# A change to a kernel

A Trainium2 kernel in Tile for eight cores. Each change is traced through the code before it is run; then its result is given, and at the end why.

## The inputs

From the reference program:

~~~python
D_MODEL = 1024
BATCH = 1
SEQ = 256
DEPTH = 2
CTX_LEN = 256
GRID_W = 64
ROPE_BASE = 10000.0
EPS = 1e-6
DA_HEADS = 4
DA_DIM = 64
DA_VDIM = 2 * DA_DIM
Q_BLOCK = 128
SW_HEADS = 8
SW_KV_HEADS = 2
SW_GROUP = SW_HEADS // SW_KV_HEADS
SW_DIM = 64
WINDOW = 128
RT_HEADS = 4
RT_KDIM = 64
RT_VDIM = 128
RT_CHUNK = 128
BRANCH_W = 512
N_BRANCH = 3
SPLIT_SIZES = (
    DA_HEADS * 2 * DA_DIM, DA_HEADS * 2 * DA_DIM, DA_HEADS * DA_VDIM,
    SW_HEADS * SW_DIM, SW_KV_HEADS * SW_DIM, SW_KV_HEADS * SW_DIM,
    RT_HEADS * RT_KDIM, RT_HEADS * RT_KDIM, RT_HEADS * RT_VDIM,
    RT_HEADS * RT_VDIM,
    N_BRANCH * D_MODEL,
)
D_IN = sum(SPLIT_SIZES)
N_EXPERTS = 16
N_GROUPS = 4
EXPERTS_PER_GROUP = N_EXPERTS // N_GROUPS
TOP_K = 2
D_EXPERT = 512
kernel_name = "hybrid_diffusion_trunk_diffattn_swa_retnet_groupmoe"
_drawn_inputs = setup_float32
def setup_float32(seed: int = 0) -> dict:
    key = jax.random.key(0)
    ks = jax.random.split(key, 24)
    nrm = lambda k, shape, s: jax.random.normal(k, shape, jnp.float32) * s
    L, D, E, F = DEPTH, D_MODEL, N_EXPERTS, D_EXPERT
    gamma_logit = jnp.log(2.0 ** (5.0 + jnp.arange(RT_HEADS, dtype=jnp.float32)) - 1.0)
    return {
        "x": nrm(ks[0], (BATCH, SEQ, D), 1.0),
        "c": nrm(ks[1], (BATCH, D), 1.0),
        "ctx": nrm(ks[2], (BATCH, CTX_LEN, D), 1.0),
        "c_ctx": nrm(ks[3], (D,), 1.0),
        "w_ada": nrm(ks[4], (L, D, 6 * D), 0.5 * D ** -0.5),
        "b_ada": nrm(ks[5], (L, 6 * D), 0.01),
        "norm_mix_g": 1.0 + nrm(ks[6], (L, D), 0.05),
        "norm_ffn_g": 1.0 + nrm(ks[7], (L, D), 0.05),
        "w_in": nrm(ks[8], (L, D, D_IN), D ** -0.5),
        "diff_lambda": nrm(ks[9], (L, 4, DA_DIM), 0.1),
        "diff_subln_g": 1.0 + nrm(ks[10], (L, DA_VDIM), 0.05),
        "swa_sink": nrm(ks[11], (L, SW_HEADS), 0.5),
        "ret_decay": gamma_logit + nrm(ks[12], (L, 2, RT_HEADS), 0.1),
        "ret_gn_g": 1.0 + nrm(ks[13], (L, RT_HEADS * RT_VDIM), 0.05),
        "w_branch": nrm(ks[14], (L, N_BRANCH, BRANCH_W, D), BRANCH_W ** -0.5),
        "w_out": nrm(ks[15], (L, D, D), D ** -0.5),
        "router_w": nrm(ks[16], (D, E), D ** -0.5),
        "router_b": nrm(ks[17], (E,), 0.01),
        "w_exp_gate": nrm(ks[18], (L, E, D, F), D ** -0.5),
        "w_exp_up": nrm(ks[19], (L, E, D, F), D ** -0.5),
        "w_exp_down": nrm(ks[20], (L, E, F, D), F ** -0.5),
        "final_g": 1.0 + nrm(ks[21], (D,), 0.05),
    }
def setup_float32(seed=0):
    import zlib
    import numpy as np
    out = dict(_drawn_inputs(seed))
    spreads = {}
    factors = {'swa_sink': 8.0}
    for name, (base, spread) in spreads.items():
        noise = np.random.default_rng([zlib.crc32(name.encode()), seed]).standard_normal(out[name].shape)
        drawn = base * np.exp(spread * noise) if base else spread * noise
        out[name] = jnp.asarray(drawn.astype(out[name].dtype))
    for name, factor in factors.items():
        out[name] = (out[name] * factor).astype(out[name].dtype)
    return out
def setup_inputs():
    return {k: jnp.asarray(v).astype(jnp.bfloat16) for k, v in setup_float32(0).items()}
~~~

## The kernel

This version passes the check below. Parts that the changes do not touch are left out, as marked.

~~~python
import math
import numpy as np
import ml_dtypes
from concourse import mybir, bass
BF = mybir.dt.bfloat16
F32 = mybir.dt.float32
ALU = mybir.AluOpType
AF = mybir.ActivationFunctionType
AX = mybir.AxisListType
G8 = [list(range(8))]
ALLC = ("core_a", "core_b", "hbm")
NBF = ml_dtypes.bfloat16
def input_shard_spec():
    return {
        "w_exp_gate": (None, ALLC, None, None),
        "w_exp_up": (None, ALLC, None, None),
        "w_exp_down": (None, ALLC, None, None),
        "w_out": (None, ALLC, None),
    }
def host_tables():
    t = {}
    eye = np.eye(128, dtype=np.float32)
# ... lines 23 to 29 left out
    slot = np.tile(np.arange(128, dtype=np.float32), (128, 1))
# ... lines 31 to 33 left out
    cols = np.tile(np.arange(64, dtype=np.float32), 4)
    ang = np.concatenate([rows[:, None] * inv, cols[:, None] * inv], axis=-1).astype(np.float32)
    cos = np.tile(np.cos(ang).T, (4, 1)).astype(np.float32)
    sin = np.tile(np.sin(ang).T, (4, 1)).astype(np.float32)
# ... lines 38 to 41 left out
    gp = np.tile(np.array([4, 3, 2, 1], np.float32), (128, 1))
# ... lines 43 to 78 left out
def kernel(tc, ins, outs):
    nc = tc.nc
    V, S, P, T, D = nc.vector, nc.scalar, nc.gpsimd, nc.tensor, nc.sync
    tabs = {k: nc.inline_tensor(np.ascontiguousarray(v), name="tb_" + k) for k, v in host_tables().items()}
    from contextlib import ExitStack
    with ExitStack() as es:
        es.enter_context(tc.manual_schedule(engines={mybir.EngineType.SP}))
        cp = es.enter_context(tc.sbuf_pool(name="cp", bufs=1))
        wp = es.enter_context(tc.sbuf_pool(name="wp", bufs=1))
        ap = es.enter_context(tc.sbuf_pool(name="ap", bufs=1))
        pp = es.enter_context(tc.psum_pool(name="pp", bufs=1))
        dp = es.enter_context(tc.tile_pool(name="dram", bufs=1, space=bass.MemoryType.DRAM))
        def big(shape, dt=F32):
            return pp.tile(shape, dt, name="big", tag="big", bufs=4)
        def trp(shape, dt=BF):
            return pp.tile(shape, dt, name="trp", tag="trp", bufs=2)
        def sm(shape):
            return pp.tile(shape, F32, name="sm", tag="sm", bufs=2)
# ... lines 97 to 101 left out
        def evac(out, in_, eng=None):
            _ev[0] ^= 1
            if eng == "v" or (eng is None and _ev[0]):
                V.tensor_copy(out, in_)
            else:
                S.activation(out, in_, AF.Copy)
# ... lines 108 to 111 left out
        DEP = mybir.DependencyInfo(mybir.DependencyClass.Sync, mybir.DependencyReason.DATA)
        ORD = mybir.DependencyInfo(mybir.DependencyClass.NoSync, mybir.DependencyReason.DATA)
        chain = []
        st8 = {}
        gate_ = [None, 0]
        def after(i, j):
            tc.add_manual_dep(i.ins, j.ins.name, ORD, reason="issue order")
        pfd = [6]
        def pf(out, in_):
            i = D.dma_start(out=out, in_=in_)
            if len(chain) >= pfd[0]:
                tc.add_manual_dep(i.ins, chain[-pfd[0]].ins.name, DEP, reason="bounded prefetch depth")
            if gate_[0] is not None:
                tc.add_manual_dep(i.ins, gate_[0].ins.name, DEP, reason="prefetch window")
                gate_[1] -= 1
                if gate_[1] == 0:
                    gate_[0] = None
            chain.append(i)
        def window(inst, depth):
            pfd[0] = depth
            gate_[0], gate_[1] = inst, depth
        def rsqrt(out, in_, n, eps, scale=1.0):
            x = ap.tile([128, 64], F32, name="nx", tag="nx", bufs=2)[:, 0:n]
            xh = ap.tile([128, 64], F32, name="nh", tag="nh", bufs=2)[:, 0:n]
            w = ap.tile([128, 64], F32, name="nw", tag="nw", bufs=2)[:, 0:n]
# ... lines 137 to 145 left out
        svA = cp.tile([32, 128], BF, name="svA")
        S.dma_start(out=svA[0:8, :], in_=ins["c"][0].rearrange("(k p) -> k p", p=128))
        S.dma_start(out=svA[8:16, :], in_=ins["c_ctx"][:].rearrange("(k p) -> k p", p=128))
        sp = cp.tile([128, 8], F32, name="sp")
        cb = cp.tile([128, 512], BF, name="cb")
        S.dma_start(out=cb[:], in_=tabs["cb"][:])
        s128 = sp[:, 4:5]
        ident, rot, tri, slot = cb[:, 0:128], cb[:, 128:256], cb[:, 256:384], cb[:, 384:512]
        def load_adaA(l):
            w = wp.tile([128, 8, 256], BF, name="wadaA", tag="wadaA", bufs=1)
            src = ins["w_ada"][l].rearrange("(k p) c -> p k c", p=128)[:, :, bass.ds(pid * 256, 256)]
            for k in range(0, 8, 4):
                pf(w[:, k:k + 4], src[:, k:k + 4])
            return w
        def load_adaB(l):
            w = wp.tile([128, 8, 512], BF, name="wadaB", tag="wadaB", bufs=1)
            src = ins["w_ada"][l].rearrange("(k p) c -> p k c", p=128)[:, :, bass.ds(pid * 512 + 2048, 512)]
            for k in range(0, 8, 2):
                pf(w[:, k:k + 2], src[:, k:k + 2])
            return w
# ... lines 166 to 168 left out
        xr = ap.tile([64, 1024], BF, name="xr", tag="h1")
        for z in range(2):
            D.dma_start(out=xr[32 * z:32 * z + 32, :], in_=ins["x" if z == 0 else "ctx"][0][bass.ds(pid * 32, 32), :])
        rdk = cp.tile([128, 4, 4], BF, name="rdk")
        D.dma_start(out=rdk[:], in_=ins["ret_decay"][:].rearrange("l f h -> (l f h)").unsqueeze(0).broadcast_to([128, 16]).rearrange("p (a h) -> p a h", h=4))
        D.dma_start(out=sp[:], in_=tabs["pf"][bass.ds(pid * 128, 128), :])
        es = ap.tile([64, 1152], BF, name="es", tag="vs")
        fgr = cp.tile([4, 256], BF, name="fgr")
        dl = ap.tile([128, 2, 4, 64], BF, name="dl", tag="cgs")
        snk = cp.tile([128, 2, 8], BF, name="snk")
        hgn = cp.tile([128, 2, 2, 128], BF, name="hgn")
        rwb = cp.tile([128, 8, 16], BF, name="rwb")
        rb = cp.tile([128, 16], BF, name="rb")
        def small_loads():
            D.dma_start(out=es[:], in_=tabs["es"][:])
            D.dma_start(out=fgr[:], in_=ins["final_g"][:].rearrange("(r f) -> r f", r=4))
            D.dma_start(out=dl[:].rearrange("p l a b -> p (l a b)"),
                        in_=ins["diff_lambda"][:].rearrange("l a b -> (l a b)").unsqueeze(0).broadcast_to([128, 512]))
            D.dma_start(out=snk[:].rearrange("p l h -> p (l h)"), in_=ins["swa_sink"][:].rearrange("l h -> (l h)").unsqueeze(0).broadcast_to([128, 16]))
            D.dma_start(out=hgn[:, 0].rearrange("p l f -> p (l f)"), in_=ins["diff_subln_g"][:].rearrange("l f -> (l f)").unsqueeze(0).broadcast_to([128, 256]))
            for l in range(2):
                D.dma_start(out=hgn[:, 1, l, :], in_=ins["ret_gn_g"][l:l + 1, bass.ds(hq * 128, 128)].broadcast_to([128, 128]))
            D.dma_start(out=rwb[:], in_=ins["router_w"][:].rearrange("(k p) e -> p k e", p=128))
            D.dma_start(out=rb[:], in_=ins["router_b"][:].unsqueeze(0).broadcast_to([128, 16]))
        sv = cp.tile([128, 128], BF, name="sv")
        V.memset(sv[:], 0.0)
        def load_win(l):
            src = ins["w_in"][l].rearrange("(k p) c -> p k c", p=128)
            wk = wp.tile([128, 8, 256], BF, name="wk", tag="wk", bufs=1)
            wq = wp.tile([128, 8, 320], BF, name="wq", tag="wq", bufs=1)
            wv = wp.tile([128, 8, 320], BF, name="wv", tag="wv", bufs=1)
            wc = wp.tile([128, 8, 128], BF, name="wc", tag="wc", bufs=1)
            wg = wp.tile([128, 8, 384], BF, name="wg", tag="wg", bufs=1)
            def ld(dst, off, n):
                h = 4 if n > 64 else 8
                for k in range(0, 8, h):
                    pf(dst[:, k:k + h], src[:, k:k + h, bass.ds(off, n)])
            ld(wk[:, :, 0:128], hq * 128 + 512, 128)
            ld(wk[:, :, 128:192], kvq * 64 + 2048, 64)
            ld(wk[:, :, 192:256], hq * 64 + 2560, 64)
            if l == 0:
                small_loads()
                D.dma_start(out=cr[:], in_=tabs["cr"][:])
                pfd[0] = 3
            ld(wq[:, :, 0:128], hq * 128, 128)
            ld(wq[:, :, 128:192], hq * 128 + 1536, 64)
            ld(wq[:, :, 192:256], hq * 64 + 2304, 64)
            ld(wq[:, :, 256:320], hq * 128 + 1600, 64)
            ld(wv[:, :, 0:128], hq * 128 + 1024, 128)
            ld(wv[:, :, 128:192], kvq * 64 + 2176, 64)
            ld(wv[:, :, 192:320], hq * 128 + 2816, 128)
            def rest():
                ld(wc[:], hq * 128 + 3328, 128)
                for b in range(3):
                    ld(wg[:, :, b * 128:(b + 1) * 128], pid * 128 + (3840 + b * 1024), 128)
            if l == 0:
                rope_tabs()
                st8["rest"] = rest
            else:
                rest()
            return wk, wq, wv, wc, wg
        def load_mid(l):
            wb = wp.tile([128, 3, 4, 128], BF, name="wb", tag="wb", bufs=1)
            wo = wp.tile([128, 1024], BF, name="wo", tag="wo", bufs=1)
            for b in range(3):
                pf(out=wb[:, b], in_=ins["w_branch"][l, b].rearrange("(k p) c -> p k c", p=128)[:, :, bass.ds(pid * 128, 128)])
            pf(out=wo[:], in_=ins["w_out"][l])
            return wb, wo
        def ld_exp(shape, src):
            t = wp.tile(shape, BF, name="we", tag="we", bufs=6)
            step = shape[1] // 4
            for k in range(0, shape[1], step):
                pf(t[:, k:k + step], src[:, k:k + step])
            return t
        def load_gu(l):
            r = []
            for e in range(2):
                a = ld_exp([128, 8, 512], ins["w_exp_gate"][l, e].rearrange("(k p) c -> p k c", p=128))
                b = ld_exp([128, 8, 512], ins["w_exp_up"][l, e].rearrange("(k p) c -> p k c", p=128))
                r.append((a, b))
            return r
        def load_dn(l):
            for e in range(2):
                ew[l][e] += (ld_exp([128, 4, 1024], ins["w_exp_down"][l, e].rearrange("(k p) c -> p k c", p=128)),)
        def vecs():
            for l in range(2):
                D.dma_start(out=sv[6 * l:6 * l + 2, :], in_=ins["b_ada"][l, bass.ds(pid * 256, 256)].rearrange("(i p) -> i p", p=128))
                D.dma_start(out=sv[6 * l + 2:6 * l + 6, :], in_=ins["b_ada"][l, bass.ds(pid * 512 + 2048, 512)].rearrange("(i p) -> i p", p=128))
                D.dma_start(out=sv[12 + 6 * l:14 + 6 * l, :], in_=ins["norm_mix_g"][l, bass.ds((pid % 4) * 256, 256)].rearrange("(i p) -> i p", p=128))
                D.dma_start(out=sv[14 + 6 * l:18 + 6 * l, :], in_=ins["norm_ffn_g"][l, bass.ds((pid % 2) * 512, 512)].rearrange("(i p) -> i p", p=128))
        cr = cp.tile([128, 512], F32, name="cr")
        cs = cr[:].rearrange("p (a b) -> p a b", a=2)
        sf = cp.tile([128, 256], F32, name="sf")
        csq = sf[:, 0:256].rearrange("p (a b) -> p a b", a=2)
        wmask = cp.tile([128, 256], BF, name="wmask")
        def rope_tabs():
            D.dma_start(out=sf[:], in_=tabs["sf"][bass.ds(sq * 128, 128), :])
            D.dma_start(out=wmask[:], in_=tabs["sb"][bass.ds(sq * 128, 128), :])
        win = [load_win(0), None]
        mid = [None, None]
        cf = cp.tile([128, 584], F32, name="cf")
        def loads2():
            st8["wB0"] = load_adaB(0)
            vecs()
            D.dma_start(out=cf[:], in_=tabs["cf"][:])
            st8["rest"]()
            mid[0] = load_mid(0)
            ew[0] = load_gu(0)
        ew = [None, None]
# ... lines 278 to 280 left out
        ones = cp.tile([128, 128], BF, name="ones")
# ... lines 282 to 284 left out
        svtA = cp.tile([128, 20], F32, name="svtA")
        V.tensor_copy(svtA[:], svpA[:, 0:20])
        tcd = cp.tile([128, 16], F32, name="tcd")
        S.activation(tcd[:], svtA[:, 0:16], AF.Tanh, scale=0.5)
        tc2 = cp.tile([128, 16], F32, name="tc2")
        P.tensor_scalar(tc2[:], tcd[:], 1.0, 0.5, ALU.add, ALU.mult)
        cnd = cp.tile([128, 16], F32, name="cnd")
        P.tensor_tensor(cnd[:], tc2[:], svtA[:, 0:16], ALU.mult)
        cond = cp.tile([128, 2, 2, 8], BF, name="cond")
        P.tensor_copy(cond[:, 0].rearrange("p a b -> p (a b)"), cnd[:])
        P.tensor_tensor(cond[:, 1].rearrange("p a b -> p (a b)"), cnd[:], cond[:, 0].rearrange("p a b -> p (a b)"), ALU.subtract)
        wd = [cp.tile([128, 4, 128], F32, name=f"wd{l}") for l in range(2)]
        dt = ap.tile([128, 2, 128], F32, name="dt", tag="snd0")
        P.iota(dt[:], [[-128, 2], [1, 128]], base=0, channel_multiplier=-1, allow_small_or_imprecise_dtypes=True)
        P.tensor_scalar(dt[:], dt[:], s128, None, ALU.add)
        dm = ap.tile([128, 2, 2, 128], BF, name="dm", tag="ho1")
        nd = ap.tile([128, 2, 2, 128], F32, name="nd", tag="snd1")
# ... lines 302 to 304 left out
        def decay_logs():
            rz = cp.tile([128, 4], F32, name="rz")
            V.tensor_copy(rz[:], rdk[:, :, bass.ds(vh, 1)].rearrange("p a h -> p (a h)"))
            ra = cp.tile([128, 4], F32, name="ra")
            S.activation(ra[:], rz[:], AF.Abs)
            S.activation(ra[:], ra[:], AF.Exp, scale=-1.0)
            y = cp.tile([128, 4], F32, name="ly")
            u = cp.tile([128, 4], F32, name="lu")
            V.tensor_scalar_add(u[:], ra[:], 1.0)
            V.tensor_scalar_mul(y[:], ra[:], 0.7)
            for it in range(2):
                ey = cp.tile([128, 4], F32, name=f"ey{it}")
                S.activation(ey[:], y[:], AF.Exp)
                n_, d_ = cp.tile([128, 4], F32, name=f"hn{it}"), cp.tile([128, 4], F32, name=f"hd{it}")
# ... lines 319 to 326 left out
        lg = cp.tile([128, 4], F32, name="lg")
        lg256 = cp.tile([128, 4], F32, name="lg256")
        nlg = cp.tile([128, 4], F32, name="nlg")
        decay_logs()
        def decay_consts():
            for l in range(2):
                t0 = ap.tile([128, 4, 128], F32, name="t0", tag="mt", bufs=2)
                t1 = ap.tile([128, 4, 128], F32, name="t1", tag="mu", bufs=1)
                f0, f1 = slice(2 * l, 2 * l + 1), slice(2 * l + 1, 2 * l + 2)
                S.activation(t0[:, 0:2], nd[:, 0], AF.Exp, scale=lg[:, f0])
                S.activation(t1[:, 0:2], nd[:, 1], AF.Exp, scale=lg[:, f1])
                S.activation(t0[:, 2:4], dt[:], AF.Exp, scale=lg[:, f0], bias=lg256[:, f0])
                S.activation(t1[:, 2:4], dt[:], AF.Exp, scale=nlg[:, f1], bias=lg256[:, f1])
                pool_(t0[:, 0:2], t0[:, 0:2], dm[:, 0], ALU.mult)
                P.tensor_tensor(t1[:, 0:2], t1[:, 0:2], dm[:, 1], ALU.mult)
                P.tensor_tensor(wd[l][:], t0[:], t1[:], ALU.add)
        modA = [cp.tile([128, 2, 8, 2], F32, name=f"modA{l}") for l in range(2)]
        modB = [cp.tile([128, 4, 8, 2], F32, name=f"modB{l}") for l in range(2)]
        dA1 = dp.tile([2, 2048], F32, name="dA1")
        dB = [dp.tile([2, 4096], F32, name=f"dB{l}") for l in range(2)]
        def exchange(dst, src, pat, kw, sizes=None):
            with tc.collective(replica_groups=G8, shared_outs=[dst], sems=1) as cc:
                i = cc.remote_dma_broadcast_einops(dst, src, remote_sem=cc.sems[0], sizes=sizes, **{kw: pat})
                w = cc.wait_inc(cc.sems[0], i, acquire=[dst])
            return w
        def exchange2(ds, ss, pat, kw, sizes=None):
            with tc.collective(replica_groups=G8, shared_outs=ds, sems=len(ds)) as cc:
                for n, (dst, src) in enumerate(zip(ds, ss)):
                    i = cc.remote_dma_broadcast_einops(dst, src, remote_sem=cc.sems[n], sizes=sizes, **{kw: pat})
                    w = cc.wait_inc(cc.sems[n], i, acquire=[dst])
            return w
        def ada_mm(w, nblk, first=None):
            pa = sm([128, nblk, 2, 2])
            for i in range(nblk):
                for k in range(8):
                    mm = T.matmul(pa[:, i], w[:, k, i * 128:(i + 1) * 128], cond[:, :, :, k], start=(k == 0), stop=(k == 7))
                    if first is not None:
                        after(mm, first)
            return pa
        def ada_fin(l, pa, nblk, bias, gain, iscol, dstt, dram, nm):
            bt = ap.tile([128, 2, nblk], F32, name=nm + "b", tag=nm + "b")
            V.tensor_scalar(bt[:, 0], bias, sp[:, iscol:iscol + 1], None, ALU.add)
            V.tensor_scalar(bt[:, 1], gain, sp[:, iscol:iscol + 1], sp[:, iscol + 1:iscol + 2], ALU.mult, ALU.add)
            mo = ap.tile([128, nblk, 2], F32, name=nm, tag=nm)
# ... lines 371 to 375 left out
            if dram is not None:
# ... lines 377 to 379 left out
                rows = ap.tile([4, 2, 128], F32, name="adar", tag="cgt")
# ... lines 381 to 388 left out
        natB = [None, None]
        def load_nat(l):
            nb = 2 - l
            n = wp.tile([128, nb, 4, 256], F32, name="natB", tag="natB", bufs=1)
            src = dB[l][0:nb, :].rearrange("z (m r f) -> r z m f", m=4, r=4)
            for a in range(2):
                for r in range(4):
                    D.dma_start(out=n[a * 64 + r * 16:a * 64 + r * 16 + 16].rearrange("p z m f -> p (z m) f"),
                                in_=src[r].rearrange("z m f -> (z m) f").unsqueeze(0).broadcast_to([16, 4 * nb, 256]))
            natB[l] = n
        def load_natA():
            n = wp.tile([128, 2, 2, 256], F32, name="natA", tag="natA", bufs=1)
            src = dA1[:].rearrange("z (m r f) -> r z m f", m=2, r=4)
            for a in range(2):
                for r in range(4):
                    D.dma_start(out=n[a * 64 + r * 16:a * 64 + r * 16 + 16].rearrange("p z m f -> p (z m) f"),
                                in_=src[r].rearrange("z m f -> (z m) f").unsqueeze(0).broadcast_to([16, 4, 256]))
            return n
        anchor = {}
        def gather_hT(hTs):
            h = [ap.tile([128, 8, 256], BF, name=f"h{z}", tag=f"h{z}") for z in range(2)]
            anchor["h1"] = exchange2([x[:].rearrange("p k (r i) -> p k r i", r=8) for x in h], hTs, "R p k i -> S p k R i", "repeat")
            return h
# ... lines 412 to 416 left out
        x2 = ap.tile([128, 8, 64], BF, name="x2", tag="cgt")
# ... lines 418 to 421 left out
        r0 = ap.tile([128, 64], F32, name="r0", tag="r0")
        rsqrt(r0[:], pn0[:], 64, 1e-6, 1.0 / 1024)
        xt = ap.tile([128, 8, 64], F32, name="xt", tag="mu")
        V.tensor_tensor(xt[:], xpt[:], r0[:].unsqueeze(1).broadcast_to([128, 8, 64]), ALU.mult)
        xo = cp.tile([128, 2, 256], F32, name="xo")
# ... lines 427 to 431 left out
        fg = cp.tile([128, 256], BF, name="fg")
# ... lines 433 to 435 left out
        rw = cp.tile([128, 8, 16], F32, name="rw")
# ... lines 437 to 439 left out
        for z in range(2):
            xz = xt[:, :, 32 * z:32 * z + 32]
            V.tensor_tensor(xz, xz, modA[0][:, 1, :, z:z + 1].broadcast_to([128, 8, 32]), ALU.mult)
            hT = ap.tile([128, 8, 32], BF, name="hT", tag="hT", bufs=2)
            hlast[0] = V.tensor_tensor(hT[:], xz, modA[0][:, 0, :, z:z + 1].broadcast_to([128, 8, 32]), ALU.add)
            hx.append(hT[:])
        hx = gather_hT(hx)
        svt = cp.tile([128, 24], F32, name="svt")
        lam = cp.tile([128, 2], F32, name="lam")
        nlam = cp.tile([128, 2], F32, name="nlam")
        gsub = cp.tile([128, 2, 128], F32, name="gsub")
        nsk = cp.tile([128, 2, 2], F32, name="nsk")
        skf = cp.tile([128, 2, 2], F32, name="skf")
        def pool_(*a):
            after(P.tensor_tensor(*a), anchor["h1"])
        def small_consts():
            lt1 = ap.tile([128, 2, 2, 64], F32, name="lt1", tag="mt", bufs=2)
            pool_(lt1[:], dl[:, :, 0:4:2, :], dl[:, :, 1:4:2, :], ALU.mult)
            ls = cp.tile([128, 4], F32, name="ls")
            V.tensor_reduce(ls[:].rearrange("p (a b) -> p a b", a=2), lt1[:], AX.X, ALU.add)
            le = cp.tile([128, 2, 2], F32, name="le")
            S.activation(le[:].rearrange("p a b -> p (a b)"), ls[:], AF.Exp)
            P.tensor_tensor(lam[:], le[:, :, 0], le[:, :, 1], ALU.subtract)
            lam_init = [0.8 - 0.6 * math.exp(-0.3 * l) for l in range(2)]
            for l in range(2):
                P.tensor_scalar(lam[:, l:l + 1], lam[:, l:l + 1], lam_init[l], 0.0, ALU.add, ALU.add)
                P.tensor_scalar(gsub[:, l, :], hgn[:, 0, l, :], 1.0 - lam_init[l], 0.0, ALU.mult, ALU.add)
            P.tensor_scalar(nlam[:], lam[:], -1.0, 0.0, ALU.mult, ALU.add)
            P.tensor_copy(skf[:], snk[:, :, bass.ds(ph2, 2)])
            P.tensor_scalar(nsk[:], skf[:], -1.0, 0.0, ALU.mult, ALU.add)
        rwz = [None, None]
        csb = [None, None]
        def router_consts(l):
            nb = 2 - l
            w = cp.tile([128, 2, 8, 16], F32, name=f"rwz{l}")
            pl = sm([64, 16])
            for z in range(nb):
                V.tensor_tensor(w[:, z], rw[:], modB[l][:, 2, :, z:z + 1].broadcast_to([128, 8, 16]), ALU.mult)
                for j in range(8):
                    T.matmul(pl[32 * z:32 * z + 32, :], modB[l][:, 1, j, z:z + 1].broadcast_to([128, 32]), rw[:, j, :], start=(j == 0), stop=(j == 7))
            c = cp.tile([64, 16], F32, name=f"csb{l}")
            V.tensor_copy(c[0:32 * nb], pl[0:32 * nb])
            rwz[l], csb[l] = w, c
        def mixers(l, hx, hooks):
            nb = 2 - l
            wk, wq, wv, wc, wg = win[l]
            ho = [ap.tile([128, 8, 128], BF, name=f"ho{z}", tag=f"ho{z}") for z in range(nb)]
            for z in range(nb):
                hoi = V.tensor_copy(ho[z][:], hx[z][:, :, bass.ds(vsq * 128, 128)])
            if l == 1:
                window(hoi, 5)
                mid[1] = load_mid(1)
                ew[1] = load_gu(1)
                load_dn(1)
            kr = ap.tile([128, 2, 512], BF, name="kr", tag="kr")
            pk = [big([128, 512]) for _ in range(2)]
            for z in range(2):
                for i in range(2):
                    for k in range(8):
                        mk = T.matmul(pk[i][:, z * 256:(z + 1) * 256], wk[:, k, i * 128:(i + 1) * 128], hx[z][:, k, :], start=(k == 0), stop=(k == 7))
                    evac(kr[:, i, z * 256:(z + 1) * 256], pk[i][:, z * 256:(z + 1) * 256])
                if z == 0:
                    mk0 = mk
            if l == 0:
                window(mk0, 5)
                loads2()
            wb, wo = mid[l]
            qr = [ap.tile([128, 3, 128], BF, name=f"qr{z}", tag=f"qr{z}") for z in range(nb)]
            def queries(z):
                pq = big([128, 3, 128])
                for i, (c0, c1) in enumerate(((0, 128), (128, 256), (256, 320))):
                    for k in range(8):
                        T.matmul(pq[0:c1 - c0, i, :], wq[:, k, c0:c1], ho[z][:, k, :], start=(k == 0), stop=(k == 7))
                V.tensor_scalar_mul(qr[z][:, 0:2, :], pq[:, 0:2, :], 0.125)
                S.activation(qr[z][0:64, 2, :], pq[0:64, 2, :], AF.Copy, scale=0.125)
            def rope(raw, tab, np_, n):
                pr = sm([128, 256])
                T.matmul(pr[0:np_, 0:n], rot[0:np_, 0:np_], raw, start=True, stop=True)
                t1 = ap.tile([128, 256], F32, name="rp1", tag="rp1", bufs=2)
                t2 = ap.tile([128, 256], F32, name="rp2", tag="rp2", bufs=2)
                m = raw.shape[1]
                w = n // m
                v1 = t1[0:np_, 0:n].rearrange("p (m w) -> p m w", m=m)
                v2 = t2[0:np_, 0:n].rearrange("p (m w) -> p m w", m=m)
                V.tensor_tensor(v1, raw, tab[0:np_, 0, :].unsqueeze(1).broadcast_to([np_, m, w]), ALU.mult)
                V.tensor_tensor(v2, pr[0:np_, 0:n].rearrange("p (m w) -> p m w", m=m), tab[0:np_, 1, :].unsqueeze(1).broadcast_to([np_, m, w]), ALU.mult)
                anchor["v"] = V.tensor_tensor(raw, v1, v2, ALU.add)
            vs = ap.tile([128, 4, 320], BF, name="vs", tag="vs")
            def values(t):
                pv = big([128, 512])
                for k in range(8):
                    anchor["pe"] = T.matmul(pv[:, 0:320], hx[t // 2][:, k, (t % 2) * 128:(t % 2) * 128 + 128], wv[:, k, :], start=(k == 0), stop=(k == 7))
                evac(vs[:, t, :], pv[:, 0:320])
            queries(0)
            rope(kr[:, 0:1, 0:256], cs, 128, 256)
            rope(kr[0:64, 1:2, 0:256], cs, 64, 256)
            hooks[2]()
            values(0)
# ... lines 538 to 543 left out
            def kt_of(z):
                return (0, 1, 2, 3) if z == 0 else (2, 3)
            so = [ap.tile([128, 3, 128], BF, name=f"so{z}", tag=f"so{z}") for z in range(nb)]
            oall = [ap.tile([128, 8, 384], BF, name=f"oall{z}", tag=f"oall{z}") for z in range(nb)]
            cgs = ap.tile([128, 2, 128], F32, name="cgs", tag="cgs")
            def scores(z, br):
                n = len(kt_of(z)) * 128
                off = 0 if z == 0 else 256
                p = ap.tile([128, 2, n], BF, name=f"p{br}", tag=f"p{br}{z}")
                st = ap.tile([128, 6], F32, name=f"st{br}", tag=f"st{br}", bufs=2)
# ... lines 554 to 586 left out
            def ret_scores(z):
                kts = kt_of(z)
                n = len(kts)
                ps = big([128, 4, 128])
                for i, kt in enumerate(kts):
                    T.matmul(ps[:, i, :], kr[64:128, 1, kt * 128:(kt + 1) * 128], qr[z][64:128, 1, :], start=True, stop=True)
                sT = ap.tile([128, 4, 128], BF, name="sT", tag="sT", bufs=2)
                V.tensor_tensor(sT[:, 0:n, :], ps[:, 0:n, :], wd[l][:, 0:n, :], ALU.mult)
                return sT
            def transposed(src, n):
                pt = trp([128, 4, 128])
                for i in range(n):
                    T.transpose(pt[:, i, :], src[:, i * 128:(i + 1) * 128], ident)
                aT = ap.tile([128, 4, 128], BF, name="aT", tag="aT", bufs=3)
                evac(aT[:, 0:n, :], pt[:, 0:n, :])
                return aT
            def out_da_ret(z, p, st, sT):
# ... lines 604 to 609 left out
                bst = ap.tile([128, 6], F32, name="bst", tag="bst", bufs=2)
                V.bn_stats(bst[:], po[:, 1, :])
                va = ap.tile([128, 8], F32, name="va", tag="va", bufs=2)
# ... lines 613 to 616 left out
                jk = ap.tile([128, 128], BF, name="djk", tag="djk", bufs=2)
                S.activation(jk[:], po[:, 0, :], AF.Square, scale=va[:, 3:4], accum_out=va[:, 2:3])
                rsqrt(va[:, 4:6], va[:, 1:3], 2, 1e-6)
                on = ap.tile([128, 2, 128], BF, name="don", tag="don", bufs=2)
                V.tensor_scalar(va[:, 5:6], va[:, 5:6], st[:, 4:5], None, ALU.mult)
                V.scalar_tensor_tensor(on[:, 0, :], po[:, 0, :], va[:, 5:6], gsub[:, l, :], ALU.mult, ALU.mult)
                rn = ap.tile([128, 128], F32, name="ron", tag="ron", bufs=2)
# ... lines 624 to 626 left out
            def out_sw(z, p, st):
                kts = kt_of(z)
                n = len(kts)
                po = sm([128, 2, 64])
                for m in range(2):
                    aT = transposed(p[:, m, :], n)
                    for i, kt in enumerate(kts):
                        T.matmul(po[:, m, :], aT[:, i, :], vs[:, kt, 128:192], start=(i == 0), stop=(i == n - 1))
                on = ap.tile([128, 2, 64], BF, name="won", tag="won", bufs=2)
                V.tensor_tensor(on[:], po[:], st[:, 4:6].unsqueeze(2).broadcast_to([128, 2, 64]), ALU.mult)
                return on
            def finish_o(z, on, wn):
                pt = trp([128, 3, 128])
                T.transpose(pt[:, 0, :], on[:, 0, :], ident)
                T.transpose(pt[:, 2, :], on[:, 1, :], ident)
                T.transpose(pt[:, 1, :], wn[:].rearrange("p a b -> p (a b)"), ident)
                evac(so[z][:], pt[:])
            def ret_gate():
                pcg = big([128, 512])
                for z in range(nb):
                    for k in range(8):
                        T.matmul(pcg[:, z * 128:(z + 1) * 128], ho[z][:, k, :], wc[:, k, :], start=(k == 0), stop=(k == 7))
                cgt = ap.tile([128, 256], F32, name="cgt", tag="cgt")
                Q = nb * 128
                S.activation(cgt[:, 0:Q], pcg[:, 0:Q], AF.Tanh, scale=0.5)
                V.scalar_tensor_tensor(cgs[:].rearrange("p a b -> p (a b)")[:, 0:Q], cgt[:, 0:Q], 1.0, pcg[:, 0:Q], ALU.add, ALU.mult)
                V.tensor_tensor(cgs[:, 0:nb, :], cgs[:, 0:nb, :], hgn[:, 1, l, :].unsqueeze(1).broadcast_to([128, nb, 128]), ALU.mult)
            gt = ap.tile([128, 3, nb, 256], F32, name="gt", tag="hN")
            def gate(b, z):
                pg = big([128, 512])
                for k in range(8):
                    T.matmul(pg[:, 0:256], wg[:, k, b * 128:(b + 1) * 128], hx[z][:, k, :], start=(k == 0), stop=(k == 7))
                S.activation(gt[:, b, z, :], pg[:, 0:256], AF.Tanh, scale=0.5)
            yT = [ap.tile([128, 2, 8, 16], BF, name=f"yT{z}", tag=f"yT{z}") for z in range(nb)]
            def merge(z):
                acc = [ap.tile([128, 256], F32, name=f"acc{b}", tag=f"acc{b}", bufs=1) for b in range(3)]
                for b in range(3):
                    pb = big([128, 512])
                    for h in range(4):
                        T.matmul(pb[:, 0:256], wb[:, b, h, :], oall[z][:, 2 * h:2 * h + 2, b * 128:(b + 1) * 128], start=(h == 0), stop=(h == 3))
                    V.scalar_tensor_tensor(acc[b][:], gt[:, b, z, :], 1.0, pb[:, 0:256], ALU.add, ALU.mult)
                    if b == 1:
                        V.tensor_tensor(acc[0][:], acc[0][:], acc[1][:], ALU.add)
                V.tensor_tensor(yT[z][:].rearrange("p a r q -> p r a q"), acc[0][:].rearrange("p (r a q) -> p r a q", r=8, a=2),
                                acc[2][:].rearrange("p (r a q) -> p r a q", r=8, a=2), ALU.add)
            def proj(z):
                snd = send_tile(z)
                for a in range(2):
                    for f in range(2):
                        pw = big([128, 512])
                        T.matmul(pw[:], yT[z][:, a].rearrange("p r q -> p (r q)"), wo[:, f * 512:(f + 1) * 512], start=True, stop=True)
                        evac(snd[:, a, f * 512:(f + 1) * 512], pw[:])
                return snd
# ... lines 680 to 710 left out
        def send_tile(z):
            return ap.tile([128, 2, 1024], BF, name=f"snd{z}", tag=f"snd{z}")
        def a2a(snds):
            rcv = [ap.tile([128, 8, 256], BF, name=f"rcv{z}", tag=f"h{z}") for z in range(len(snds))]
            exchange2([x[:] for x in rcv], [x[:].rearrange("p a (r f) -> p (a r) f", r=4) for x in snds], "R (S q) b f -> S (b q) R f", "rearrange", sizes={"q": 16})
            return rcv
        def residual(l, z, rcv, m):
            pr = big([128, 512])
            for r in range(8):
                T.matmul(pr[:, 0:256], ident, rcv[:, r, :], start=(r == 0), stop=(r == 7))
            t = ap.tile([128, 256], F32, name="rt", tag="rt", bufs=2)
            V.tensor_tensor(t[:], pr[:, 0:256], natB[l][:, z, m, :], ALU.mult)
            V.tensor_tensor(xo[:, z, :], xo[:, z, :], t[:], ALU.add)
        def stats(z, tok, pool=True):
            ssp = ap.tile([128, 1], F32, name="ssp", tag="ssp", bufs=2)
            jk = ap.tile([128, 256], BF, name="sjk", tag="sjk", bufs=2)
# ... lines 727 to 732 left out
            w = ap.tile([128, 2], F32, name="stw", tag="stw", bufs=2)
            r = ap.tile([128, 2], F32, name="str", tag="str", bufs=2)
# ... lines 735 to 740 left out
        def norm_mod(z, r, gs, sh, ho, E=None):
            t = ap.tile([128, 256], F32, name="nt", tag="rt", bufs=2)
            V.scalar_tensor_tensor(t[:], xo[:, z, :], r[:, 0:1], gs, ALU.mult, ALU.mult)
            (E or V).tensor_tensor(ho[:, z, :], t[:], sh, ALU.add)
        def gather_h(z, ho):
            pt = trp([128, 2, 128])
            for jj in range(2):
                T.transpose(pt[:, jj, :], ho[:, z, jj * 128:(jj + 1) * 128], ident)
            hT = ap.tile([128, 8, 32], BF, name="hT", tag="hT", bufs=2)
            for jj in range(2):
                evac(hT[:, jj:8:2, :].rearrange("p r (a q) -> p a r q", a=2), pt[:, jj, :].rearrange("p (a r q) -> p a r q", a=2, r=4))
            return hT[:]
        def logits(l, z, pl):
            pt = trp([128, 2, 128], F32)
            for jj in range(2):
                T.transpose(pt[:, jj, :], xo[:, z, jj * 128:(jj + 1) * 128], idf)
            xT = ap.tile([128, 8, 32], F32, name="xT", tag="sT", bufs=2)
            for jj in range(2):
                evac(xT[:, jj:8:2, :].rearrange("p r (a q) -> p a r q", a=2), pt[:, jj, :].rearrange("p (a r q) -> p a r q", a=2, r=4))
            for j in range(8):
                T.matmul(pl[32 * z:32 * z + 32, :], xT[:, j, :], rwz[l][:, z, j, :], start=(j == 0), stop=(j == 7))
        def router(l, sc):
            n = 64 // (l + 1)
            A = lambda nm, f: ap.tile([64, f], F32, name=nm, tag=nm)
# ... lines 765 to 769 left out
            gtm = ap.tile([64, 16, 4], F32, name="r_gt", tag="r_gt")
            eqm = ap.tile([64, 16, 4], F32, name="r_eq", tag="r_eq")
# ... lines 772 to 792 left out
            cw = ap.tile([64, 16], F32, name="r_cb", tag="r_cb")
            V.tensor_scalar_mul(cw[0:n], ws[0:n], gm[0:n, 0:1])
            return cw
        def moe(l, rcvs):
            nb = 2 - l
            CAP = 112 if l == 0 else 96
            T_ = nb * 32
            A = nb * 2
            N = nb * 256
            pl = sm([64, 16])
            hn = ap.tile([128, 2, 256], BF, name="hn", tag="hn")
            sc = ap.tile([64, 16], F32, name="r_sc", tag="r_sc")
            for z in range(nb):
                residual(l, z, rcvs[z], 0)
                r = stats(z, True, z == nb - 1)
                logits(l, z, pl)
                zp = slice(32 * z, 32 * z + 32)
                V.scalar_tensor_tensor(sc[zp], pl[zp], r[zp, 1:2], csb[l][zp], ALU.mult, ALU.add)
                S.activation(sc[zp], sc[zp], AF.Exp, scale=-1.0)
                norm_mod(z, r, natB[l][:, z, 2, :], natB[l][:, z, 1, :], hn)
            cw = router(l, sc)
            hN = ap.tile([128, 4, 1024], BF, name="hN", tag="hN", bufs=1)
            ca = ap.tile([128, 4, 16], F32, name="ca", tag="ca")
            with tc.collective(replica_groups=G8, shared_outs=[hN[:, 0:A, :], ca[:, 0:A, :]], sems=2) as cc:
                i0 = 0
                for z in range(nb):
                    i0 += cc.remote_dma_broadcast_einops(hN[:, 2 * z:2 * z + 2, :].rearrange("p a (r f) -> p (a r) f", r=4), hn[:, z, :], remote_sem=cc.sems[0],
                                                         repeat="R (b q) f -> S (R q) b f", sizes={"q": 16})
                i1 = cc.remote_dma_broadcast_einops(ca[:, 0:A, :], cw[0:T_, :], remote_sem=cc.sems[1], repeat="R (a q) f -> S (R q) a f", sizes={"q": 16})
                cc.wait_inc(cc.sems[0], i0, acquire=[hN[:, 0:A, :]])
                cc.wait_inc(cc.sems[1], i1, acquire=[ca[:, 0:A, :]])
            w2 = ap.tile([128, 4, 2], F32, name="w2", tag="w2")
            w2i = V.tensor_copy(w2[:, 0:A, :], ca[:, 0:A, bass.ds(vp2, 2)])
            sel = ap.tile([128, 4, 2], F32, name="selm", tag="selm")
            V.tensor_scalar(sel[:, 0:A], w2[:, 0:A], 0.0, None, ALU.is_gt)
            whl = ap.tile([128, 4, 2, 2], BF, name="whl", tag="whl")
            V.tensor_copy(whl[:, 0:A, :, 0], w2[:, 0:A])
            V.tensor_tensor(whl[:, 0:A, :, 1], w2[:, 0:A], whl[:, 0:A, :, 0], ALU.subtract)
            pre = ap.tile([128, 2, 5, 2], BF, name="pre", tag="pre")
            V.memset(pre[:, 1, 0, :], 0.0)
            V.tensor_copy(pre[:, 0, 0:A, :], sel[:, 0:A])
            for a in range(A):
                V.tensor_tensor(pre[:, 1, a + 1, :], pre[:, 1, a, :], sel[:, a, :], ALU.add)
            pq = sm([128, 5, 2])
            pqi = T.matmul(pq[:, 0:A, :], tri, pre[:, 0, 0:A, :], start=True, stop=False)
            T.matmul(pq[:, 0:A, :], ones[:], pre[:, 1, 0:A, :], start=False, stop=True)
            pos = ap.tile([128, 4, 2], F32, name="pos", tag="pos")
            V.tensor_copy(pos[:, 0:A], pq[:, 0:A])
            pc = sm([128, 2])
            T.matmul(pc[:], ones[:], pre[:, 1, A, :], start=True, stop=True)
            snd = [send_tile(z) for z in range(nb)]
            def one_pass(base):
                Sg = ap.tile([128, 4, 2, CAP], BF, name="Sg", tag="p00")
                if base:
                    posb = ap.tile([128, 4, 2], F32, name="posb", tag="posb")
                    V.tensor_scalar_add(posb[:, 0:A], pos[:, 0:A], -float(base))
                else:
                    posb = pos
                for a in range(A):
                    for e in range(2):
                        V.tensor_scalar(Sg[:, a, e, :], slot[:, 0:CAP], posb[:, a, e:e + 1], sel[:, a, e:e + 1], ALU.is_equal, ALU.mult)
                pws = sm([128, 2, 2])
                for e in range(2):
                    for a in range(A):
                        T.matmul(pws[0:CAP, e, :], Sg[:, a, e, :], whl[:, a, e, :], start=(a == 0), stop=(a == A - 1))
                wsl = ap.tile([128, 2], F32, name="wsl", tag="wsl")
                V.tensor_reduce(wsl[0:CAP, :], pws[0:CAP], AX.X, ALU.add)
                hg = ap.tile([128, 8, 2 * CAP], BF, name="hg", tag="oall0")
                for j2 in range(4):
                    pg = big([128, 2, 256])
                    for jj in range(2):
                        j = 2 * j2 + jj
                        for a in range(A):
                            T.matmul(pg[:, jj, 0:2 * CAP], hN[:, a, j * 128:(j + 1) * 128], Sg[:, a].rearrange("p e s -> p (e s)"), start=(a == 0), stop=(a == A - 1))
                    evac(hg[:, 2 * j2:2 * j2 + 2, :], pg[:, :, 0:2 * CAP])
                he = ap.tile([128, 2, 4, CAP], BF, name="he", tag="kr")
                eo = ap.tile([128, 2, 1024], BF, name="eo", tag="oall1")
                swT = ap.tile([128, 2, 512], BF, name="swT", tag="vs")
                for e in range(2):
                    wa, wu, _ = ew[l][e]
                    pg, pu = big([128, 4, 128]), big([128, 4, 128])
                    for (w, p) in ((wa, pg), (wu, pu)):
                        for f in range(4):
                            for k in range(8):
                                T.matmul(p[:, f, 0:CAP], w[:, k, f * 128:(f + 1) * 128], hg[:, k, e * CAP:(e + 1) * CAP], start=(k == 0), stop=(k == 7))
                    t = ap.tile([128, 4, CAP], F32, name="mt", tag="mt", bufs=2)
                    g2 = pg[:, :, 0:CAP]
                    S.activation(t[:], g2, AF.Tanh, scale=0.5)
                    u = ap.tile([128, 4, CAP], F32, name="mu", tag="mu", bufs=1)
                    V.scalar_tensor_tensor(u[:], t[:], 1.0, g2, ALU.add, ALU.mult)
                    V.scalar_tensor_tensor(he[:, e], u[:], 0.5, pu[:, :, 0:CAP], ALU.mult, ALU.mult)
                if base == 0 and l == 0:
                    ada1(pqi)
                for e in range(2):
                    pt = trp([128, 4, 128])
                    for a in range(A):
                        T.transpose(pt[0:CAP, a, :], Sg[:, a, e, :], ident)
                    evac(swT[0:CAP, e, 0:N], pt[0:CAP, 0:A].rearrange("p a b -> p (a b)"))
                for e in range(2):
                    for hf_ in range(2):
                        pd = big([128, 512])
                        for f in range(4):
                            T.matmul(pd[0:CAP, :], he[:, e, f, :], ew[l][e][2][:, f, hf_ * 512:(hf_ + 1) * 512], start=(f == 0), stop=(f == 3))
                        if hf_:
                            V.tensor_scalar(eo[0:CAP, e, hf_ * 512:(hf_ + 1) * 512], pd[0:CAP, :], wsl[0:CAP, e:e + 1], None, ALU.mult)
                        else:
                            S.activation(eo[0:CAP, e, hf_ * 512:(hf_ + 1) * 512], pd[0:CAP, :], AF.Copy, scale=wsl[0:CAP, e:e + 1])
                for a in range(A):
                    for f in range(2):
                        pw = big([128, 512])
                        for e in range(2):
                            T.matmul(pw[:], swT[0:CAP, e, a * 128:(a + 1) * 128], eo[0:CAP, e, f * 512:(f + 1) * 512], start=(e == 0), stop=(e == 1))
                        dst = snd[a // 2][:, a % 2, f * 512:(f + 1) * 512]
                        if base:
                            V.tensor_tensor(dst, dst, pw[:], ALU.add)
                        else:
                            evac(dst, pw[:])
            cf1 = ap.tile([128, 1], F32, name="cf1", tag="cf1")
            ci = ap.tile([128, 1], mybir.dt.int32, name="ci", tag="ci")
            V.tensor_reduce(cf1[:], pc[:], AX.X, ALU.max)
            V.tensor_copy(ci[:], cf1[:])
            one_pass(0)
            if l == 0:
                natA = load_natA()
                window(w2i, 5)
                win[1] = load_win(1)
                st8["natA"] = natA
            cv = nc.values_load(ci[0:1, 0:1], min_val=0, max_val=512, skip_runtime_bounds_check_because="a count of at most 512 tokens")
            with tc.If(cv > CAP):
                for b in range(1, (N + CAP - 1) // CAP):
                    one_pass(CAP * b)
            return a2a(snd)
        def hook_adaB0():
            svp = trp([128, 128])
            after(T.transpose(svp[:], sv[:], ident), anchor["pe"])
            V.tensor_copy(svt[:], svp[:, 0:24])
            pa = ada_mm(st8["wB0"], 4, anchor["pe"])
            ada_fin(0, pa, 4, svt[:, 2:6], svt[:, 14:18], 2, modB[0], dB[0], "moB")
            load_nat(0)
            pfd[0] = 2
            load_dn(0)
            st8["wA"], st8["wB"] = load_adaA(1), load_adaB(1)
        def hook_router0():
            router_consts(0)
        def ada1(first):
            pa = ada_mm(st8["wA"], 2, first)
            ada_fin(1, pa, 2, svt[:, 6:8], svt[:, 18:20], 0, modA[1], dA1, "moA")
            pa = ada_mm(st8["wB"], 4, first)
            ada_fin(1, pa, 4, svt[:, 8:12], svt[:, 20:24], 2, modB[1], dB[1], "moB")
            router_consts(1)
        def hook_consts():
            decay_consts()
            small_consts()
        hooks = [(hook_adaB0, hook_router0, hook_consts), (lambda: None, lambda: None, lambda: None)]
        for l in range(2):
            nb = 2 - l
            rc = mixers(l, hx, hooks[l])
            rc = moe(l, rc)
            for z in range(nb):
                residual(l, z, rc[z], 3)
            if l == 0:
                load_nat(1)
                natA = st8["natA"]
                hn = ap.tile([128, 2, 256], BF, name="hn", tag="hn")
                hx = []
                for z in range(2):
                    r = stats(z, False, z == 1)
                    norm_mod(z, r, natA[:, z, 1, :], natA[:, z, 0, :], hn)
                    hx.append(gather_h(z, hn))
                hx = gather_hT(hx)
        r = stats(0, False)
        fo = ap.tile([128, 256], BF, name="fo", tag="hn")
        V.scalar_tensor_tensor(fo[:], xo[:, 0, :], r[:, 0:1], fg[:], ALU.mult, ALU.mult)
        fall = [wp.tile([32, 8, 512], BF, name=f"fall{c}", tag="we", bufs=6) for c in range(2)]
        with tc.collective(replica_groups=G8, shared_outs=[f[:] for f in fall], sems=2) as cc:
            inc = [0, 0]
            for c in range(2):
                for a in range(2):
                    inc[c] += cc.remote_dma_broadcast_einops(fall[c][a * 16:a * 16 + 16], fo[a * 64 + c * 32:a * 64 + c * 32 + 32, :], remote_sem=cc.sems[c], repeat="R (r q) f -> S q R (r f)", sizes={"q": 16})
            for c in range(2):
                cc.wait_inc(cc.sems[c], inc[c], acquire=[fall[c][:]])
        for c in range(2):
            (D if c == 0 else S).dma_start(out=outs[0][0].rearrange("(r p) d -> p r d", p=32)[:, :, c * 512:(c + 1) * 512], in_=fall[c][:])
~~~

## The check

Each version is built for the chip and then run in the instruction-level simulator with its race detector on. The run must end, and the outputs must be finite and agree with the reference within bounds. A version can fail by a data race, a semaphore race, a deadlock, NaN or inf, wrong values, a read of memory that it has not written, or a refusal by the build. The simulator fills memory that was never written with NaN and refuses most reads of bytes that still belong to an earlier tile. Tile gives a tile its slot at its first write; tiles of one tag take their slots in the order in which the code first writes them, while other ready work may be reordered; a deadlock over slots is found when the kernel is built.

## Change 1, to the kernel above

~~~diff
--- before.py
+++ after.py
@@ -488,7 +488,6 @@
                 hoi = V.tensor_copy(ho[z][:], hx[z][:, :, bass.ds(vsq * 128, 128)])
             if l == 1:
                 window(hoi, 5)
-                mid[1] = load_mid(1)
                 ew[1] = load_gu(1)
                 load_dn(1)
             kr = ap.tile([128, 2, 512], BF, name="kr", tag="kr")
@@ -841,6 +840,10 @@
             pc = sm([128, 2])
             T.matmul(pc[:], ones[:], pre[:, 1, A, :], start=True, stop=True)
             snd = [send_tile(z) for z in range(nb)]
+            if l == 0:
+                window(w2i, 3)
+                win[1] = load_win(1)
+                mid[1] = load_mid(1)
             def one_pass(base):
                 Sg = ap.tile([128, 4, 2, CAP], BF, name="Sg", tag="p00")
                 if base:
@@ -913,10 +916,8 @@
             V.tensor_copy(ci[:], cf1[:])
             one_pass(0)
             if l == 0:
-                natA = load_natA()
-                window(w2i, 5)
-                win[1] = load_win(1)
-                st8["natA"] = natA
+                st8["natA"] = load_natA()
+                load_nat(1)
             cv = nc.values_load(ci[0:1, 0:1], min_val=0, max_val=512, skip_runtime_bounds_check_because="a count of at most 512 tokens")
             with tc.If(cv > CAP):
                 for b in range(1, (N + CAP - 1) // CAP):
@@ -951,7 +952,6 @@
             for z in range(nb):
                 residual(l, z, rc[z], 3)
             if l == 0:
-                load_nat(1)
                 natA = st8["natA"]
                 hn = ap.tile([128, 2, 256], BF, name="hn", tag="hn")
                 hx = []
~~~

### Trace

1. The diff, hunk by hunk.
 - Hunk 1 drops `mid[1] = load_mid(1)` from `mixers(1)`. It touches tags wb and wo (bufs=1) and the `pf` chain after `window(hoi, 5)`.
 - Hunk 2 adds `window(w2i, 3)`, `load_win(1)` and `load_mid(1)` in `moe(0)`, before `one_pass`. It touches tags wk, wq, wv, wc, wg, wb, wo and the SP queue.
 - Hunk 3 drops the old window and `load_win(1)`, stores natA directly, and adds `load_nat(1)` before `nc.values_load` and `tc.If`. It touches tag natB (bufs=1), `natB[1]` and DRAM `dB[1]`.
 - Hunk 4 drops the `load_nat(1)` that followed the two calls `residual(0, z, rc[z], 3)`.

2. Is `mid[1]` set before its read? `wb, wo = mid[l]` runs in `mixers(1)`, after `moe(0)` has returned, and hunk 2 assigns it inside `moe(0)`. The shapes [128,3,4,128] and [128,1024] are unchanged. The name is bound in time.

3. Can wb and wo obtain their slots at the new place? The layer 0 readers are the `wb[:, b, h, :]` matmuls in `merge` and the `wo` matmuls in `proj`. Both belong to `mixers(0)`, whose result feeds `moe(0)` as `rcvs`. No layer 0 read of either tile comes later, so these slots free without help from the later code.

4. Can the five `load_win(1)` tiles obtain theirs? wk is read by the key matmuls, wq by `queries`, wv by `values`, wc by `ret_gate`, wg by `gate`; all belong to `mixers(0)`. For l == 1, `load_win` calls `rest()` at once. No layer 0 reader of these tiles lies beyond the mixers.

5. Does the gate form a cycle? `window(w2i, 3)` sets `pfd[0] = 3` and `gate_[1] = 3`. The first three `pf` calls (two halves of wk's first 128 columns, then the first half-K part of the next 64 columns, as `h = 4` when n > 64 and 8 otherwise) wait on w2i.
 Correction to the parenthesis: for n = 64, `h` is 8, so the third call is the whole 64-column piece. The fourth waits on chain[-3], the first of them. `w2i` copies from `ca` after its collective and needs none of these loads. In `mixers(1)`, `window(hoi, 5)` now gates the first five expert pieces; hoi reads hx only. No cycle arises here.

6. Does `load_nat(1)` read written DRAM? `dB[1]` is filled through `ada_fin(1, ..., modB[1], dB[1], "moB")` in `ada1`, called by `one_pass(0)` under `base == 0 and l == 0`. That call precedes hunk 3. The body of `ada_fin` is partly left out, but the call order is the same for dA1 and natA. The data source is in order.

7. Which tile holds the natB slot at that moment? `n = wp.tile([128, nb, 4, 256], F32, name="natB", tag="natB", bufs=1)` gives one slot. `load_nat(0)` in `hook_adaB0` takes it with nb = 2, which is 8192 bytes a partition. Readers in layer 0 are:
 - `residual(0, z, rcvs[z], 0)` with m = 0, in `moe(0)`;
 - `norm_mod` with m = 2 and m = 1, in `moe(0)`;
 - `residual(0, z, rc[z], 3)` for z = 0 and 1, after `moe(0)` returns.
 Binding `natB[1] = n` leaves `natB[0]` pointing at the old tile, so the last two are still reads of the old tile.

8. Can the new tile wait harmlessly for those reads? Its first write is the first of eight `D.dma_start` calls, on SP, which is under `manual_schedule`, so its place in SP's order stays as written. It needs the release of natB[0], which depends on both `V.tensor_tensor(t[:], pr[:, 0:256], natB[l][:, z, m, :], ALU.mult)` with m = 3. Those need `rcv`, which comes from `a2a(snd)`. The a2a follows `tc.If(cv > CAP)`, because that body's `V.tensor_tensor(dst, dst, pw[:], ALU.add)` updates snd. The `values_load`, with no engine named, and the If sit after the eight DMAs in code order, and the If is scheduled as one unit.
 So: natB[1] write, then values_load and If, then a2a, then residual m = 3, then release of natB[0], which the natB[1] write needs. The ring closes if SP takes part in the value load or branch, or if the code before the If must be placed first. Previously `load_nat(1)` came after both residuals, where the reads were already issued.

9. Do other places fail sooner? natA has its own tag and one tile. No matmul, bank or operand form is new, and no pool tag or tile size is added.

10. Weighing. The moved prefetches close. The slot inversion on natB does not depend on data: the single slot is requested before its old tile's last readers, with a control block between. A schedule placing the If without SP would be the only escape. The forecast is a slot deadlock found at build.

Verdict before the run: it deadlocks (chance of passing: 6 in 100).

### Result

The version deadlocked.

~~~text
concourse.bass_interp.DeadlockException: Deadlock detected!
Tile natB_1645 (needed by I-1646, InstDMACopy from kernel.py::396) is waiting for a slot of tag 'natB' (without tag= or offset=, a tile's tag is its name) of pool 'wp' (bufs=1); all of that tag's slots are held by natB_623.
If the tiles on a line above must be live at the same time, raise bufs= for their tag or give some of them another tag.
Core 0, ins I-1647, InstDMACopy from kernel.py::396 deadlocked waiting for instruction I-1646, InstDMACopy from kernel.py::396 to start in instruction I-1647
Core 0, ins I-1648, InstDMACopy from kernel.py::396 deadlocked waiting for instruction I-1647, InstDMACopy from kernel.py::396 to start in instruction I-1648
Core 0, ins I-1659, InstTensorLoad from kernel.py::921 deadlocked waiting for instruction I-1653, InstDMACopy from kernel.py::396 to start in instruction I-1659
Core 0, ins I-1661, BassTileConditionalBlock from kernel.py::922 deadlocked waiting for instruction I-1659, InstTensorLoad from kernel.py::921 to start in instruction I-1661
Core 0, ins I-2770, InstRemoteDMABroadcastHostgenTriggerAnt from kernel.py::355 deadlocked waiting for instru
~~~

## Trying a fix

Step 8 found it: natB_1645 (I-1646, line 396) waits for the slot held by natB_623, I-1659 (line 921) waits behind I-1653, and I-1661 (line 922) behind I-1659. The m = 3 reads need a later exchange. `load_nat(1)` must follow both residuals; a second slot would cost 8192 bytes a partition.

~~~diff
--- before.py
+++ after.py
@@ -918,5 +918,4 @@
             if l == 0:
                 st8["natA"] = load_natA()
-                load_nat(1)
             cv = nc.values_load(ci[0:1, 0:1], min_val=0, max_val=512, skip_runtime_bounds_check_because="a count of at most 512 tokens")
             with tc.If(cv > CAP):
@@ -953,4 +952,5 @@
                 residual(l, z, rc[z], 3)
             if l == 0:
+                load_nat(1)
                 natA = st8["natA"]
                 hn = ap.tile([128, 2, 256], BF, name="hn", tag="hn")
~~~

With `load_nat(1)` after the two m = 3 residuals, all readers of the old natB tile precede its replacement, and no DMA before the value load waits on them. The early window of 3, `load_win(1)` and `load_mid(1)` stay. Their tiles need only releases from `mixers(0)`, and natA has its own slot. No space is added. The remaining risk is a fault in the moved prefetches that the deadlock hid, through a left-out line; it looks small. Chance of passing: 92 in 100.

The patched version passed the check.

The run confirms that the deadlock is gone and that no second fault hid behind it; the patched version was not run on a chip. The patch cures the fault. It gives up the early place of `load_nat(1)` and keeps the earlier `load_win(1)` and `load_mid(1)` with the window of 3, which this run tested together without the early `load_nat(1)`. No other printed place needs mending.

## Why change 1 failed

Tile gives a new tile of a one-slot tag its place only after the last use of the old one. A first write on a manually ordered queue therefore must not stand ahead of an instruction on which those last uses depend. The rule comes from slot allocation together with SP's fixed order. Before the change, `load_nat(1)` stood after both residuals of layer 0, and that order protected it.

On a chip. The build stops while the instructions are being ordered, so no program exists and nothing reaches a chip.

The trace in hindsight. The forecast was right. Steps 7 and 8 decided it: the single slot with its late readers, and the control block between the new write and those readers.

Step 5 first gave a wrong piece for the third load, and its own correction puts that right.

Step 8 left open "if SP takes part in the value load or branch". The message settles the value load, which waits for a DMA copy from `load_nat` to start. Step 6 noted that `ada_fin` is partly left out; the finding does not need it.

The patched version keeps the moved `load_win(1)` and `load_mid(1)`, so the closings of steps 2 to 5 agree with its pass.

To carry over. When a load into a bufs=1 tag is moved earlier on a manually ordered queue, list the old tile's last readers and check that none depends on something that must follow the load on that queue, such as a value load and the conditional block behind it.
